# A change to a kernel

A Trainium2 kernel in raw Bass. Each change is traced through the code before it is run; then its result is given, and at the end why.

## The inputs

From the reference program:

~~~python
D_MODEL = 1024
BATCH = 1
SEQ = 256
DEPTH = 1
GRID_W = 64
CTX_LEN = 256
EPS = 1e-6
N_MOD = 6
D_HY = 512
HY_ORDER = 2
HY_BANDS = 16
HY_EMB = 1 + 2 * HY_BANDS
HY_FFN = 64
HY_DECAY_TARGET = 1e-2
HY_FAST_PCT = 0.3
HY_SLOW_PCT = 1.5
NA_HEADS = 8
HEAD_DIM = 64
D_NA = NA_HEADS * HEAD_DIM
WIN_ROWS = 8
WIN_COLS = 16
ROPE_THETA = 10000.0
NEG_INF = -1e30
PEER_HEADS = 8
PEER_N_KEYS = 128
PEER_N_EXPERTS = PEER_N_KEYS * PEER_N_KEYS
PEER_TOPK = 16
PEER_D_KEY = 256
PEER_D_HALF = PEER_D_KEY // 2
PEER_BLOCK = 128
COL_HY = 0
COL_Q = COL_HY + 3 * D_HY
COL_K = COL_Q + D_NA
COL_V = COL_K + D_NA
COL_G_HY = COL_V + D_NA
COL_G_NA = COL_G_HY + D_MODEL
N_PROJ = COL_G_NA + D_MODEL
DEPTH_2 = 2
N_HEADS = 8
HEAD_DIM_2 = 128
N_KV_HEADS = 2
Q_PER_KV = N_HEADS // N_KV_HEADS
ATTN_WIDTH = N_HEADS * HEAD_DIM_2
KV_WIDTH = N_KV_HEADS * HEAD_DIM_2
IDX_HEADS = 8
IDX_DIM = 64
TOPK_MAX = 256
Q_BLOCK = 128
ROPE_THETA_2 = 500000.0
ROPE_FRACTION = 4
SSD_EXPAND = 2
SSD_HEAD_DIM = 64
def setup_inputs(seed=0):
    out = dict(first_inputs(seed))
    for name, value in second_inputs(seed + 1).items():
        if name != "x":
            out[name + "_2"] = value
    return out
def setup_inputs(seed=0):
    import zlib
    import numpy as np
    out = dict(_drawn_inputs(seed))
    spreads = {}
    factors = {'q_norm_g': 5.428,
     'k_norm_g': 4.98,
     'na_rpb': 13.408,
     'ssd_conv_b_2': 4.934,
     'ssd_norm_w_2': 3.517,
     'ffn_conv_b_2': 5.364,
     'norm_final_w_2': 8.05,
     'hy_sin_freq': 3.373,
     'norm_ffn_w_2': 4.513}
    for name, (base, spread) in spreads.items():
        noise = np.random.default_rng([zlib.crc32(name.encode()), seed]).standard_normal(out[name].shape)
        drawn = base * np.exp(spread * noise) if base else spread * noise
        out[name] = jnp.asarray(drawn.astype(out[name].dtype))
    for name, factor in factors.items():
        out[name] = (out[name] * factor).astype(out[name].dtype)
    return out
~~~

## The kernel

This version passes the check below. Parts that the changes do not touch are left out, as marked.

~~~python
import math
from contextlib import ExitStack
import numpy as np
import concourse.bass as bass
from concourse import mybir
from concourse.alu_op_type import AluOpType as ALU
ACT = mybir.ActivationFunctionType
F32 = mybir.dt.float32
F32R = mybir.dt.float32r
I32 = mybir.dt.int32
U32 = mybir.dt.uint32
AX = mybir.AxisListType.X
P = 128
SEQ, D = 256, 1024
TT = SEQ // P
KD = D // P
# ... lines 17 to 29 left out
FFN = 2816
FT = FFN // P
CHUNK = 1024
RING = 6
SPLIT_RING = 4
GLU_RING = 8
# ... lines 36 to 60 left out
    for p_ in pos:
# ... lines 62 to 75 left out
    L = SEQ
# ... lines 77 to 107 left out
def pack(parts):
    at, where = 0, {}
# ... lines 110 to 113 left out
def lay_out(i):
# ... lines 115 to 184 left out
    up = i["ffn_w_up_2"].reshape(LAYERS, D, 2, FT // 2, 2 * P).transpose(0, 1, 3, 2, 4).reshape(LAYERS, D, 2 * FFN)
# ... lines 186 to 191 left out
    bank, before, held, r = {}, {}, [0] * BANKS, 0
# ... lines 193 to 203 left out
        bank[(name, i)], before[(name, i)] = b, held[b]
# ... lines 205 to 208 left out
    add = lambda name, n=1, first=0: g.extend((name, first + i) for i in range(n))
# ... lines 210 to 255 left out
        L = f"L{l}."
# ... lines 257 to 283 left out
FIRST_CHUNKS, CONTEXT_AT, SPECTRA_AT = 3, (3, 4, 5, 6), (7, 9)
# ... lines 285 to 292 left out
def weight_order(turn):
# ... lines 294 to 307 left out
    two = lambda j: (2 * j, 2 * j + 1)
# ... lines 309 to 318 left out
    at = len(w)
# ... lines 320 to 322 left out
    for n in reversed(range(LATE_DOTS)):
        w.insert(at + LATE_AT[n], ("w_adaT", None, ADA_DOTS - LATE_DOTS + n, CHUNK, turn[LATE_AFTER[n]] + 1, True, False))
    for m in range(16):
        w.append(("w_pq", None, m, CHUNK, turn[("pq", m)] + 1, True, True))
    for l in range(LAYERS):
        L = f"L{l}."
# ... lines 329 to 334 left out
        rows("w2_ps", L + "ps", 2, two, 8, l=l)
        rows("w2_o", L + "wo", 2, two, l=l, last_by_tile=True)
        for c in range(FT // 2 + 1):
            if c < FT // 2:
                w.extend(("w2_up", l, 4 * c + m, CHUNK, turn[(L + "up", 4 * c + m)] + 1, True, True) for m in range(4))
            for k in range(2 * c - 2, 2 * c):
                if k >= 0:
                    last = k == FT - 1
                    done = ("dn", 3) if c == FT // 2 else ("up", 4 * c + 3)
                    w.append(("w2_dn", l, k, CHUNK, turn[(L + done[0], done[1])] + (last or c < FT // 2), last, True))
# ... lines 345 to 347 left out
        self.eng, self.steps, self.n, self.last = eng, steps, 0, None
# ... lines 349 to 352 left out
    def reaches(self, ins, sem, value):
        ins.then_inc(sem, 1)
        self.last = (sem, value)
    def settle(self):
        self.eng.wait_ge(*self.last)
def build(nc, d, where, out):
    ctx = ExitStack()
    sb = lambda n, cols, rows=P, dt=F32: ctx.enter_context(nc.sbuf_tensor(n, [rows, cols], dt))
    order = psum_order()
    turn = {g: n for n, g in enumerate(order)}
    assert len(turn) == len(order)
    bank_of, before_of = psum_banks(order)
    wplan = weight_order(turn)
    split_chunks = [c for c, w in enumerate(wplan) if w[6]]
    split_turn = {c: n for n, c in enumerate(split_chunks)}
    inner_turn = {c: n for n, c in enumerate(c for c, w in enumerate(wplan) if not w[5])}
    SPLIT_OUT = ("nao", "mT") + tuple(f"L{l}.{n}" for l in range(LAYERS) for n in ("hTt", "o", "yT", "mT", "fT"))
    hi_turn = {g: n for n, g in enumerate(g for g in order if g[0] in SPLIT_OUT)}
    wring = ctx.enter_context(nc.sbuf_tensor("wring", [P, RING, CHUNK], F32))
    with nc.sbuf_tensor("pair_rows", [P, 4 * SPLIT_RING * CHUNK], F32) as pair_rows:
# ... lines 373 to 380 stand in the diff
    consts, cols = sb("consts", n_c), sb("cols", n_v)
    dve_junk = sb("dve_junk", D)
    small = sb("small_values", 1024)
    ARENA = 24520
    arena = sb("arena", ARENA)
    psum = ctx.enter_context(nc.psum_tensor("psum", [P, BANKS, 512], F32))
    def K(name):
        a, n = where["consts"][name]
        return consts[:, a:a + n]
    def V(name, j=0, n=1):
        a, _ = where["cols"][name]
        return cols[:, a + j:a + j + n]
    def area(at, *shape):
        n = int(np.prod(shape))
        assert at + n <= ARENA, (at, n)
        ap = arena[:, at:at + n]
        if len(shape) == 2:
            ap = ap.rearrange("p (a b) -> p a b", b=shape[1])
        if len(shape) == 3:
            ap = ap.rearrange("p (a b c) -> p a b c", b=shape[1], c=shape[2])
        return ap
    def sm(at, n):
        return small[:, at:at + n]
# ... lines 404 to 426 left out
    def S(name):
        if name not in sems:
            sems[name] = ctx.enter_context(nc.semaphore(name))
        return sems[name]
# ... lines 431 to 439 left out
    for n_, c_ in enumerate(split_chunks):
        who = "vector" if wplan[c_][0] in ("w2_up", "w2_dn") or 0 <= c_ - second_block < 2 else "pool"
# ... lines 442 to 444 left out
        who, count = low_turn[n]
        return (lo_ready_v if who == "vector" else lo_ready), count
    dot_turn = {c: n for n, c in enumerate(c for c, w in enumerate(wplan) if w[0] == "w_adaT")}
# ... lines 448 to 475 left out
    def bank(name, i):
        return psum[:, bank_of[(name, i)], :]
    def wait_filled(eng, name, i):
        due(eng, name, i)
        eng.wait_ge(psum_filled, turn[(name, i)] + 1)
    def read_value(name, i):
        return bank_read[bank_of[(name, i)]], before_of[(name, i)] + 1
    def wait_read(eng, name, i):
        due(eng, name, i)
        eng.wait_ge(*read_value(name, i))
# ... lines 486 to 528 left out
    HY_AT, NA_AT = KD, KD + HY_T
# ... lines 530 to 590 left out
    batch_from = {a_: q for q, (a_, _) in enumerate(batches)}
# ... lines 592 to 599 left out
    def split_freed(at):
        return picks_in[8 + at // PAIR][-1] + 1
    def split_rows_freed(at):
        return split_freed(2 * SPLIT_RING * CHUNK + at)
# ... lines 604 to 606 left out
    dot_junk = [dve_junk[:], area(A_CTX + 16 + 2 * BATCH * P, D)]
# ... lines 608 to 617 left out
    AT_AT = KD
# ... lines 619 to 625 left out
    acs_rows = nc.dram_tensor("acs_rows", (LAYERS, 64 * P), F32).ap()
    def decay_rows(l, i, half):
        first = (32 * (i % TT) + HPG * (i // TT) + 4 * half) * P
        return acs_rows[l:l + 1, first:first + 4 * P].to_broadcast([P, 4 * P])
    st = area(12032, 4, 512)
    zs = area(14080, TT, SSD_INNER)
    xbcT = area(18176, 24, SEQ)
    sig2 = area(18176, TT, 2048)
    merged2 = area(8448, TT, D)
    GLU_AT = KD
    conv_o = area(5632, 8, SEQ)
    final_w = area(12032, D)
    amax2, asum2, ainv2 = sm(12, 8), sm(20, 8), sm(28, 8)
    x64, u64, v64 = sm(40, 64), sm(104, 64), sm(168, 64)
    dtb, alog, dskip = sm(244, 64), sm(308, 64), sm(372, 64)
    SCALE2 = HD2 ** -0.5
    def index_heads(b_):
        if b_ < 2:
            return 0, P, list(range(b_, IDX_HEADS, 2))
        first = 4 * ((b_ - 2) // 2) + b_ % 2
        return 1, SEQ, [first, first + 2]
    MAGIC = 1.5 * 2.0 ** 23
    C1, C2_, C3 = 6.28125, 0.0019350051879882812, 3.0199159819e-07
    BIG = lambda l: f"L{l}."
    def row_b(name, a, n):
        return d[name][0:1, a:a + n].to_broadcast([P, n])
    block = ctx.enter_context(nc.Block())
# ... lines 653 to 658 left out
    def _(sp):
        for c, (name, l, i, n, *_) in enumerate(wplan):
# ... lines 661 to 672 left out
            src = d[name][i] if l is None else d[name][l, i]
# ... lines 674 to 676 left out
    def _(pe):
        state = {"turn": 0, "chunk": 0}
        def open_(name, i, early=False):
            if not early:
                assert turn[(name, i)] == state["turn"], (name, i, order[state["turn"]])
                state["turn"] += 1
            if before_of[(name, i)]:
                pe.wait_ge(bank_read[bank_of[(name, i)]], before_of[(name, i)])
            return bank(name, i)
        def close(ins):
            ins.then_inc(psum_filled, 1)
        def take(name, l=None):
            while state["chunk"] in dot_turn:
                state["chunk"] += 1
            c = state["chunk"]
            assert wplan[c][:2] == (name, l), (wplan[c], name, l)
            state["chunk"] += 1
            if c not in split_turn:
                pe.wait_ge(weights_in[c % RING], 16 * (c // RING + 1))
                return wring[:, c % RING, :]
            n, width = split_turn[c], wplan[c][3]
            pe.wait_ge(*low_done(n))
            return w_hi[:, n % SPLIT_RING, 0:width], w_lo[:, n % SPLIT_RING, 0:width]
        def chunk_used(ins):
# ... lines 701 to 722 stand in the diff
            if last_by_tile:
                k_parts -= 2
            for kp in range(k_parts):
                if before and kp == k_parts // 2:
                    before()
                if later and kp == k_parts - 1:
                    later()
                if ready:
                    for k in range(nk * kp, nk * kp + nk):
                        ready(k)
                w = take(name, l)
                for n, g in enumerate(outs):
                    last = kp == k_parts - 1 and not last_by_tile
                    m = rows_mm(o[n], srcs[n] + nk * kp, nk, g[1] % 2, w, 512, kp == 0, last)
                    if last:
                        close(m)
                if not last:
                    chunk_used(m)
            if last_by_tile:
                two = [take(name, l), take(name, l)]
                for n, g in enumerate(outs):
                    for j, w in enumerate(two):
                        m = rows_mm(o[n], srcs[n] + nk * (k_parts + j), nk, g[1] % 2, w, 512, False, j == 1)
                        if j == 0 and n == len(outs) - 1:
                            m.then_inc(weights_used, 1)
                    close(m)
            if early:
                state["turn"] += len(outs)
# ... lines 751 to 759 stand in the diff
                n = s.shape[0]
                m = nc.tensor.transpose(o[0:s.shape[-1], j * n:(j + 1) * n], s, ident[0:n, 0:n])
            close(m)
        tile = lambda t: slice(t * P, (t + 1) * P)
        def tiles_turned(name, n):
            o = []
            for t in range(TT):
                for k in range(KD):
                    if not t:
                        o.append(open_(name, k))
# ... lines 770 to 772 left out
                    if t:
                        close(m)
        def ada_columns(ci):
            wait_read(pe, "ada", ci)
            o = open_("adaT", ci)
# ... lines 778 to 780 left out
            close(m)
        def ada(ch):
            o = open_("ada", ch)
            for kk in range(KD):
                if kk % 2 == 0:
                    w = take("w_ada")
                wk = w[:, kk % 2 * 512:kk % 2 * 512 + 512]
                m = mm(o[0:2, :], cT[:, kk, :], wk, kk == 0, kk == KD - 1)
                if kk % 2 and kk < KD - 1:
                    chunk_used(m)
            close(m)
# ... lines 792 to 794 left out
        for i in range(3):
# ... lines 796 to 801 left out
            o = open_("mlp", i)
# ... lines 803 to 805 left out
            close(mm(o[0:64, 0:SEQ], HW(f"f{i + 1}")[0:64, :], rhs, True, True))
# ... lines 807 to 809 left out
        for i in FILTER_ORDER:
            o = open_("filter", i)
            t, j = i // 4, i % 4
            close(mm(o, mlp_h[0:64, tile(t)], HW("f4")[0:64, j * 512:(j + 1) * 512], True, True))
        ada_columns(3)
        pe.wait_ge(S("hyc_in"), 16)
        for o_ in range(2):
            pe.wait_ge(S("filters_ready"), o_ + 1)
            for i in range(4):
                o = open_("dftf", 4 * o_ + i)
                f, kind = i % 2, i // 2
                for t in range(TT):
                    m = mm(o, HC3("dft_s" if kind else "dft_c", SEQ)[:, t, tile(f)],
                           filt[:, t, 2 * o_ + kind, :], t == 0, t == TT - 1)
                close(m)
            o = open_("nyq", o_)
            for t in range(TT):
                m = mm(o[0:1, :], HC("alt")[:, t:t + 1], filt[:, t, 2 * o_, :], t == 0, t == TT - 1)
            close(m)
        o = open_("absum", 0)
        for o_ in range(2):
            pe.wait_ge(S("abs_added"), o_ + 1)
            for j in range(4):
                m = mm(o[:, 4 * o_ + j:4 * o_ + j + 1], abs_sum[:, o_, tile(j)], ones[:, 0:1], o_ + j == 0, o_ + j == 4)
        close(m)
        pe.wait_ge(S("scaled"), 1)
        for k in range(KD):
            transposes("hT0", k, [xs0[:, t, tile(k)] for t in range(TT)])
        ws = [take("w_in_hy") for _ in range(FIRST_CHUNKS)]
        first = [open_("zhy", m_) for m_ in range(FIRST_CHUNKS)]
# ... lines 840 to 847 stand in the diff
            feature_mm("w_in_hy", None, "zhy", m_)
            if m_ in CONTEXT_AT:
                for k in context_ks(m_):
                    transposes("hcT", k, [xc[:, t, tile(k)] for t in range(TT)])
            if m_ in SPECTRA_AT:
                n = SPECTRA_AT.index(m_)
                wait_read(pe, "absum", 0)
                o = open_("rrow", n)
                for j in range(4):
                    m = mm(o[:, tile(j)], rcol[:, 4 * n + j:4 * n + j + 1].to_broadcast([P, P]), ident, j == 0, j == 3)
                close(m)
# ... lines 859 to 863 left out
        for o_ in range(2):
            for t in range(TT):
                wait_read(pe, "vrow" if o_ == 0 else "yrow", t)
            for i in range(4):
                f, kind = i // 2, i % 2
                o = open_("spec", 4 * o_ + i)
                for t in range(TT):
                    m = mm(o, HC3("dft_i" if kind else "dft_c", SEQ)[:, t, tile(f)], vrow[:, t, :],
                           t == 0, t == TT - 1)
                close(m)
            columns_of_rows("w_in", None, [("zqkv", 2 + 4 * o_ + n) for n in range(4)], [0, 0, KD, KD])
            pe.wait_ge(S("product_ready"), 2 * o_ + 2)
            for m_ in range(HY_T):
                o = open_("conv", 4 * o_ + m_)
                for f in range(2):
                    mm(o[:, 0:SEQ], prod_r[:, f, tile(m_)], HC3("idft_r", SEQ)[:, f, :], f == 0, False)
                    m = mm(o[:, 0:SEQ], prod_i[:, f, tile(m_)], HC3("idft_i", SEQ)[:, f, :], False, f == 1)
                close(m)
# ... lines 882 to 894 left out
        def na_scores(h):
            p_, s_ = h // 2, slice(64 * (h % 2), 64 * (h % 2) + 64)
            for t in range(TT):
                o = open_("nas", 2 * h + t)
                q = naqT[s_, p_, tile(t)]
                mm(o[:, 0:SEQ], q, naqT[s_, 4 + p_, :], True, False)
                close(mm(o[:, SEQ:2 * SEQ], q, nakcT[s_, p_, :], False, True))
# ... lines 902 to 905 left out
        def na_out(h):
            for t in range(TT):
                wait_read(pe, "nap", 2 * h + t)
            o = open_("nao", h)
            p_ = h // 2
            for j in range(4):
                v = qkv[:, j, D + p_ * P:D + (p_ + 1) * P] if j < 2 else kvc[:, j - 2, 512 + p_ * P:512 + (p_ + 1) * P]
                m = mm(o[:, 0:SEQ], v, napT[:, j, :], j == 0, j == 3)
            close(m)
        gate_banks = []
        def half_gates(h):
            c, part = (h - 1) // 2, (h - 1) % 2
# ... lines 918 to 929 left out
        def branch_columns(name, first, half):
            at_ = (HY_AT, NA_AT)[first // 4]
# ... lines 932 to 944 left out
        def gate_rows(name, first, part):
            pe.wait_ge(S("ada_cols"), part)
# ... lines 947 to 962 left out
        columns_of_rows("w_out", None, [("wout", 0), ("wout", 1)], [0, 0], early=True,
                        before=lambda: merged_turned("mT", merged, 1, 2), ready=lambda k: wait_read(pe, "mT", k))
# ... lines 965 to 971 left out
        for q_ in range(4):
            for m_ in range(4 * q_, 4 * q_ + 4):
                feature_mm("w_pq", None, "pq", m_, None if m_ else lambda k: pe.wait_ge(S("modulated_lo"), 2 * KD + k + 1))
# ... lines 975 to 990 left out
        def first_columns(l, second_tile):
            L, ws = f"L{l}.", []
# ... lines 993 to 1027 left out
        for l in range(LAYERS):
# ... lines 1029 to 1082 left out
            def attended(t):
                for b_ in range(2 * t + 2):
                    wait_read(pe, L + "p", 2 * t + b_)
                for c in range(KVH):
# ... lines 1087 to 1090 left out
                    close(m)
# ... lines 1092 to 1096 left out
            def decay_sums():
                pe.wait_ge(S("adt_ready"), l + 1)
                o = open_(L + "acs", 0)
                for c in range(TT):
                    mm(o[:, 32 * c:32 * c + 32], upto, adt[:, 32 * c:32 * c + 32], c == 0, False)
                close(mm(o[:, 64:96], ones, adt[:, 0:32], False, True))
# ... lines 1103 to 1115 left out
            for c in range(TT):
                o = open_(L + "cb", c)
                for g in range(4):
                    m = mm(o[:, tile(g)], xbcT[:, 16 + g, tile(c)], xbcT[:, 20 + g, tile(c)], g == 0, g == 3)
                close(m)
            wait_read(pe, L + "Brow", 0)
            def states():
                pe.wait_ge(S("xdec_ready"), l + 1)
                for g in range(4):
                    close(mm(open_(L + "st", g), Brow[:, tile(g)], Xdec[:, 512 * g:512 * g + 512], True, True))
            def ssd_out(i):
                g, c = i // TT, i % TT
                pe.wait_ge(S("decay_ready"), 8 * l + i + 1)
                o = open_(L + "y", i)
                for h in range(HPG):
                    m = mm(o[:, SSD_P * h:SSD_P * (h + 1)], Lm[:, i % 2, tile(h)],
                           Xdt[:, c, 512 * g + SSD_P * h:512 * g + SSD_P * (h + 1)], h == 0, h == HPG - 1)
                close(m)
                if c:
                    wait_read(pe, L + "st", g)
                    close(mm(open_(L + "yo", i), xbcT[:, 20 + g, tile(c)], st[:, g, :], True, True))
# ... lines 1137 to 1148 left out
            columns_of_rows("w2_ps", l, [(L + "ps", 0), (L + "ps", 1)], [0, 0], 8,
                            ready=lambda k: wait_read(pe, L + "yT", k))
            columns_of_rows("w2_ps", l, [(L + "ps", 2), (L + "ps", 3)], [0, 0], 8, early=True,
                            before=lambda: merged_turned(L + "mT", merged2, 0, 3 + 2 * l))
            columns_of_rows("w2_o", l, [(L + "wo", 0), (L + "wo", 1)], [0, 0], early=True,
                            before=lambda: merged_turned(L + "mT", merged2, 1, 4 + 2 * l),
                            ready=lambda k: wait_read(pe, L + "mT", k))
            columns_of_rows("w2_o", l, [(L + "wo", 2), (L + "wo", 3)], [0, 0], last_by_tile=True)
            tiles_turned(L + "fT", 1 + 2 * l)
            for c in range(FT // 2 + 1):
                if c == 1:
                    down = [open_(L + "dn", n, early=True) for n in range(4)]
                if c < FT // 2:
                    for m_ in range(4):
                        feature_mm("w2_up", l, L + "up", 4 * c + m_,
                                   None if 4 * c + m_ else lambda k: wait_read(pe, L + "fT", k))
                if c == FT // 2:
                    pe.wait_ge(S("glu_ready"), FT * l + FT)
                    last_two = [take("w2_dn", l), take("w2_dn", l)]
                    for n in DOWN_ORDER:
                        for k, w in zip((FT - 2, FT - 1), last_two):
                            m = rows_mm(down[n], GLU_AT + k % GLU_RING, 1, n % 2, w, 512, False, k == FT - 1,
                                        at=512 * (n // 2))
                            if k == FT - 2 and n == 3:
                                m.then_inc(weights_used, 1)
                        close(m)
                    break
                for k in range(2 * c - 2, 2 * c) if c else ():
                    w = take("w2_dn", l)
                    pe.wait_ge(S("glu_ready"), FT * l + k + 1)
                    for n in range(4):
                        m = rows_mm(down[n], GLU_AT + k % GLU_RING, 1, n % 2, w, 512, k == 0, False,
                                    at=512 * (n // 2))
# ... lines 1182 to 1184 left out
    def _(act):
        a = Progress(act, S("scalar_steps"))
        A = nc.scalar.activation
# ... lines 1188 to 1191 left out
        def weights_high(n, c):
# ... lines 1193 to 1198 left out
            a.reaches(A(w_hi[:, n % SPLIT_RING, 0:width], wring[:, c % RING, 0:width], ACT.Copy), hi_ready, n + 1)
        streams[id(act)] = SplitStream(weights_high)
        def read_high(name, i, out_, in_, **kw):
            wait_filled(act, name, i)
            a.reaches(A(out_, in_, ACT.Copy, **kw), S("read_high"), hi_turn[(name, i)] + 1)
        def read_out(name, i, out_, in_, func=ACT.Copy, **kw):
            wait_filled(act, name, i)
            a.reaches(A(out_, in_, func, **kw), *read_value(name, i))
        def norm_std(n, srcs):
            for s_, v in enumerate(srcs):
# ... lines 1209 to 1212 left out
        def norm_tiles(n, halves, ready):
            a.done(A(lnw[:, 0:1], K("epscol"), ACT.Sqrt))
            summed = []
            for i in halves:
                c, t = i // 2, i % 2
                half = slice(512 * c, 512 * c + 512)
                second = t in summed
                ready(i)
                part = ss[:, 2 + t:3 + t] if second else ss[:, t:t + 1]
                a.done(A(xs[:, t, half], x[:, t, half], ACT.Square, accum_out=part))
                a.settle()
                if second:
                    a.reaches(A(std[:, t:t + 1], part, ACT.Sqrt, scale=1.0 / D, bias=mean_half[:, t:t + 1]),
                             S("tile_std"), 2 * n + t + 1)
                else:
                    a.done(A(mean_half[:, t:t + 1], part, ACT.Identity, scale=1.0 / D, bias=K("epscol")))
                    summed.append(t)
        def queries_high():
            act.wait_ge(S("ada_cols"), 1)
            for k in range(KD):
                wait_filled(act, "hfT", k)
                a.reaches(A(a_hi[:, k, :], bank("hfT", k)[:, 0:SEQ], ACT.Identity, scale=mod_a[:, 2, k:k + 1],
                            bias=ada_col[:, 8 + k:9 + k]), S("modulated_hi"), 2 * KD + k + 1)
        def modulated_high(n, ks):
            for k in ks:
                wait_read(act, ("hT0", "hcT")[n], k)
                at_ = KD * (n % 2) + k
# ... lines 1240 to 1275 left out
        for m_ in range(12):
# ... lines 1277 to 1283 left out
        def squares(part):
            for t in range(TT):
                wait_read(act, "zqkv", 2 * part + t)
                a.reaches(A(na_sq[:, t, :], qkv[:, t, 512 * part:512 * part + 512], ACT.Square), S("na_squares"),
                          2 * part + t + 1)
        def norm_roots(part, at, n):
            act.wait_ge(S("na_sumsq"), part + 1)
# ... lines 1291 to 1415 left out
        for l in range(LAYERS):
# ... lines 1417 to 1450 left out
            for b_ in range(6):
                wait_filled(act, L + "is", b_)
# ... lines 1453 to 1458 left out
            def exponentials(t, first):
# ... lines 1460 to 1469 left out
                act.sem_inc(S("exp2"), 1)
# ... lines 1471 to 1506 left out
            for half in range(2):
                act.dma_start(dve_junk[:, 512 * half:512 * half + 512], decay_rows(l, 0, half)
                              ).then_inc(S(f"decay_rows_in{half}"), 16)
            for i in range(SSD_G * TT):
# ... lines 1511 to 1513 left out
                for half in range(2):
                    rows = dve_junk[:, 512 * half:512 * half + 512]
# ... lines 1516 to 1544 left out
            for g in range(SSD_G):
                for t in range(TT):
                    xg = X[:, t, 512 * g:512 * g + 512]
                    ins = A(xg, xg, ACT.Copy, scale=ginv[:, 4 * t + g:4 * t + g + 1])
# ... lines 1549 to 1554 left out
            for k in range(KD):
                if k % 4 == 0:
                    weights_upto(act, *(("w2_o", l, 4) if k else ("w2_ps", l, 14)))
                read_high(L + "mT", k, a_hi[:, k, :], bank(L + "mT", k)[:, 0:SEQ])
            def half_read(i):
                if i == 0:
                    weights_upto(act, "w2_o", l, 7)
                wait_read(act, L + "wo", i)
            norm_tiles(1 + 2 * l, range(4), half_read)
            scaled_high(L + "fT", KD, f"ffnw{l}")
            def glu_high(c):
                for m_ in range(2):
                    i = 2 * c + m_
                    act.wait_ge(S("glu_value"), FT * l + i + 1)
                    a.reaches(A(a_hi[:, GLU_AT + i % GLU_RING, :], conv_o[:, c % 2 * 4 + 2 + m_, :], ACT.Copy),
                              S("glu_high"), FT * l + i + 1)
            for c in range(FT // 2):
                for m_ in range(4):
                    n, col = 4 * c + m_, 2 * c + m_ if m_ < 2 else FT + 2 * c + m_ - 2
                    wait_filled(act, L + "up", n)
                    if c >= 2:
                        act.wait_ge(S("glu_ready"), FT * l + 2 * (c - 2) + 2)
                    a.reaches(A(conv_o[:, c % 2 * 4 + m_, :], bank(L + "up", n)[:, 0:SEQ], ACT.Identity,
                                bias=V(f"fcb{l}", col), scale=V(f"fcw{l}", 2 * 2 * FT + col)),
                              S("first_tap"), 2 * FT * l + n + 1)
                    if m_ == 0 and c:
                        glu_high(c - 1)
                    if m_ >= 2:
                        i = 2 * c + m_ - 2
                        act.wait_ge(S("gate_conv"), FT * l + i + 1)
                        o = conv_o[:, c % 2 * 4 + m_ - 2, :]
                        a.reaches(A(o, o, ACT.Silu), S("gate_silu"), FT * l + i + 1)
            weights_upto(act, "w2_dn", l, FT - 1)
            glu_high(FT // 2 - 1)
# ... lines 1589 to 1595 left out
    def _(dve):
        v = Progress(dve, S("vector_steps"))
        T = nc.vector
        def weights_low(n, c):
# ... lines 1600 to 1605 left out
            v.reaches(T.tensor_tensor(w_lo[:, r, 0:width], wring[:, c % RING, 0:width], w_hi[:, r, 0:width].bitcast(F32),
                                      ALU.subtract), *low_done(n))
        streams[id(dve)] = SplitStream(weights_low)
        def readv(name, i, ins):
            v.reaches(ins, *read_value(name, i))
        def norm_scale(n, srcs, dsts):
# ... lines 1612 to 1615 left out
            for i, (s_, o) in enumerate(zip(srcs, dsts)):
# ... lines 1617 to 1620 left out
        def tiles_scaled(n, tiles=range(TT)):
            for t in tiles:
# ... lines 1623 to 1625 left out
                for half in range(2):
                    hs = slice(512 * half, 512 * half + 512)
                    v.reaches(T.tensor_scalar(xs[:, t, hs], x[:, t, hs], rinv[:, t:t + 1], None, ALU.mult),
                             S("tile_scaled"), 4 * n + 2 * t + half + 1)
        def modulated(n, name, s_, ks):
            def low(k):
                dve.wait_ge(S("modulated_hi"), KD * n + k + 1)
                at_ = KD * (n % 2) + k
                v.reaches(T.tensor_tensor(a_lo[:, at_, :], modT[n][:, k, :], a_hi[:, at_, :].bitcast(F32),
                                          ALU.subtract), S("modulated_lo"), KD * n + k + 1)
            ks = list(ks)
            for j, k in enumerate(ks):
                wait_filled(dve, name, k)
                readv(name, k, T.tensor_scalar(modT[n][:, k, :], bank(name, k)[:, 0:SEQ], mod_a[:, s_, k:k + 1],
# ... lines 1640 to 1664 left out
        def read_low(name, i, hi, lo, in_, scale=None):
            wait_filled(dve, name, i)
            dve.wait_ge(S("read_high"), hi_turn[(name, i)] + 1)
            if scale is None:
                ins = T.tensor_tensor(lo, in_, hi.bitcast(F32), ALU.subtract)
            else:
                ins = T.scalar_tensor_tensor(out=lo, in0=in_, scalar=scale, in1=hi.bitcast(F32), op0=ALU.mult,
# ... lines 1672 to 1675 left out
        def ts(o, a_, s1, s2, op0, op1=None):
# ... lines 1677 to 1719 left out
        def even_and_odd(o_):
            for t in range(TT):
                fw, bw, part = filt[:, t, 2 * o_, :], filt[:, t, 2 * o_ + 1, :], dve_junk[:, 0:512]
# ... lines 1723 to 1778 left out
        for m_ in range(12):
# ... lines 1780 to 1801 left out
        def gated_parts(at_, value, gate, sem, n):
# ... lines 1803 to 1805 left out
            v.reaches(T.tensor_tensor(a_lo[:, at_, :], value, a_hi[:, at_, :].bitcast(F32), ALU.subtract), sem, n)
# ... lines 1807 to 1826 left out
        def attention_queries():
# ... lines 1828 to 1830 left out
            dve.sem_inc(S("na_sumsq"), 1)
# ... lines 1832 to 1837 left out
            dve.sem_inc(S("queries_ready"), 1)
        def attention_keys():
# ... lines 1840 to 1847 left out
            dve.sem_inc(S("na_sumsq"), 1)
# ... lines 1849 to 1858 left out
            dve.sem_inc(S("na_rows"), 1)
# ... lines 1860 to 1898 left out
        def na_low(h):
            s_, at_ = slice(64 * (h % 2), 64 * (h % 2) + 64), NA_AT + h // 2
# ... lines 1901 to 1951 left out
        v.reaches(T.scalar_tensor_tensor(out=mod_a[:, 2, :], in0=ada_col[:, 16:24], scalar=1.0, in1=V("g2n", 0, 8),
                                        op0=ALU.add, op1=ALU.mult), S("ada_cols"), 1)
        late_dot("nao", NA_HEADS - 1)
        dve.wait_ge(S("sig_ready"), 8)
        for n in range(8):
# ... lines 1957 to 1962 left out
            else:
                readv("mix", n, T.tensor_tensor(sg, bank("mix", n), sg, ALU.mult))
                v.settle()
                ins = T.tensor_tensor(mg, mg, sg, ALU.add)
# ... lines 1967 to 2010 left out
        def pick(g):
            wait_read(dve, "ps", g // 2)
# ... lines 2013 to 2065 left out
        for _ in pick(0):
# ... lines 2067 to 2073 left out
        for _ in pick(1):
# ... lines 2075 to 2111 left out
        def first_low(l, t, quarters_):
            for q in quarters_:
# ... lines 2114 to 2116 left out
                for j in range(2):
                    k, ts_ = 2 * q + j, slice(t * P, (t + 1) * P)
                    ins = T.scalar_tensor_tensor(out=a_lo[:, k, ts_], in0=bank(name, i)[:, j * P:(j + 1) * P],
# ... lines 2120 to 2135 left out
        def conv_in(name, i, o, wcol, bcol, taps, stride, col):
            wait_filled(dve, name, i)
            ps = bank(name, i)[:, 0:SEQ]
            ts(o, ps, V(wcol, stride * (taps - 1) + col), V(bcol, col), ALU.mult, ALU.add)
            for j in range(1, taps):
                v.settle()
                ins = T.scalar_tensor_tensor(out=o[:, j:SEQ], in0=ps[:, 0:SEQ - j],
# ... lines 2143 to 2148 left out
        for l in range(LAYERS):
# ... lines 2150 to 2175 left out
            dve.sem_inc(S("roped"), 1)
            for m_ in range(24):
                conv_in(L + "xbc", m_, xbcT[:, m_, :], f"scw{l}", f"scb{l}", 4, 24, m_)
                dve.sem_inc(S("xconv"), 1)
# ... lines 2180 to 2186 left out
            def index_scores(t):
# ... lines 2188 to 2190 left out
                for h in range(IDX_HEADS):
                    b_ = next(b_ for b_ in held if h in index_heads(b_)[2])
                    at = index_heads(b_)[2].index(h)
                    dve.wait_ge(S("relued"), 6 * l + b_ + 1)
                    v.settle()
                    ins = T.scalar_tensor_tensor(out=sc, in0=bank(L + "is", b_)[:, at * n_keys:(at + 1) * n_keys],
# ... lines 2197 to 2202 left out
            def best_keys(t, r0, r1):
                n_keys = P * (t + 1)
                sc, sw = isc[:, t, 0:n_keys], iscw[:, t, 0:n_keys]
                for r in range(r0, r1):
                    a_, b_ = (sc, sw) if r % 2 == 0 else (sw, sc)
# ... lines 2208 to 2247 left out
            t2_, p_ = dve_junk[:, 0:64], dve_junk[:, 64:128]
# ... lines 2249 to 2270 left out
            def attended_low(t):
                for c in range(KVH):
                    at_ = slice(AT_AT + 4 * c, AT_AT + 4 * c + 4)
                    tok = slice(t * P, (t + 1) * P)
# ... lines 2275 to 2283 left out
            dve.sem_inc(S("acs_ready"), 1)
# ... lines 2285 to 2310 left out
            def ssd_y(i):
# ... lines 2312 to 2314 left out
                readv(L + "y", i, T.tensor_tensor(xv, xv, bank(L + "y", i), ALU.add))
                if c:
# ... lines 2317 to 2320 left out
                    readv(L + "yo", i, T.tensor_tensor(xv, xv, tmp, ALU.add))
# ... lines 2322 to 2342 left out
            for n in range(8):
                name, src, m_ = ("pa", 0, n) if n < 4 else ("ps", 1, n - 4)
# ... lines 2345 to 2350 left out
                if src == 0:
                    readv(L + name, m_, T.tensor_tensor(mg, bank(L + name, m_), sg, ALU.mult))
                else:
                    readv(L + name, m_, T.tensor_tensor(sg, bank(L + name, m_), sg, ALU.mult))
                    v.settle()
                    ins = T.tensor_tensor(mg, mg, sg, ALU.add)
                    if t:
                        v.reaches(ins, S("merged"), 3 + 2 * l + c)
                        for k in range(4 * c, 4 * c + 4):
                            read_low(L + "mT", k, a_hi[:, k, :], a_lo[:, k, :], bank(L + "mT", k)[:, 0:SEQ])
                    else:
                        v.done(ins)
            def residual(name, halves):
                for i in halves:
# ... lines 2365 to 2367 left out
                    readv(name, i, T.tensor_tensor(xv, xv, bank(name, i), ALU.add))
            residual(L + "wo", range(4))
            tiles_scaled(1 + 2 * l)
            scaled_low(L + "fT", range(KD), f"ffnw{l}")
            def glu_parts(c):
                for m_ in range(2):
                    i = 2 * c + m_
                    at_, value = GLU_AT + i % GLU_RING, conv_o[:, c % 2 * 4 + 2 + m_, :]
                    dve.wait_ge(S("glu_high"), FT * l + i + 1)
                    v.reaches(T.tensor_tensor(a_lo[:, at_, :], value, a_hi[:, at_, :].bitcast(F32), ALU.subtract),
                              S("glu_ready"), FT * l + i + 1)
            for c in range(FT // 2):
                for m_ in range(4):
                    n, col = 4 * c + m_, 2 * c + m_ if m_ < 2 else FT + 2 * c + m_ - 2
                    o, ps = conv_o[:, c % 2 * 4 + m_, :], bank(L + "up", n)[:, 0:SEQ]
                    wait_filled(dve, L + "up", n)
                    dve.wait_ge(S("first_tap"), 2 * FT * l + n + 1)
                    for j in (1, 2):
                        ins = T.scalar_tensor_tensor(out=o[:, j:SEQ], in0=ps[:, 0:SEQ - j],
                                                     scalar=V(f"fcw{l}", 2 * FT * (2 - j) + col), in1=o[:, j:SEQ],
                                                     op0=ALU.mult, op1=ALU.add)
                        if j == 1:
                            v.done(ins)
                            v.settle()
                    readv(L + "up", n, ins)
                    v.settle()
                    if m_ < 2:
                        dve.sem_inc(S("gate_conv"), 1)
                    if m_ == 0 and c:
                        glu_parts(c - 1)
                for m_ in range(2):
                    i = 2 * c + m_
                    value = conv_o[:, c % 2 * 4 + 2 + m_, :]
                    dve.wait_ge(S("gate_silu"), FT * l + i + 1)
                    v.reaches(T.tensor_tensor(value, value, conv_o[:, c % 2 * 4 + m_, :], ALU.mult),
                              S("glu_value"), FT * l + i + 1)
            glu_parts(FT // 2 - 1)
# ... lines 2405 to 2419 left out
    def _(pool):
        wait_filled(pool, "ada", 1)
        pool.dma_start(xc, d["ctx"].rearrange("p (a b) -> p a b", b=D)).then_inc(S("ctx_in"), 16)
        pool.dma_start(qk_g, row_b("qk_g", 0, 2 * HD)).then_inc(S("qk_g_in"), 16)
        def weights_low(n, c):
# ... lines 2425 to 2433 left out
            nc.gpsimd.tensor_tensor(w_lo[:, r, 0:half], wring[:, c % RING, 0:half],
                                    w_hi[:, r, 0:half].bitcast(F32), ALU.subtract)
            nc.gpsimd.tensor_tensor(w_lo[:, r, half:width], wring[:, c % RING, half:width],
                                    w_hi[:, r, half:width].bitcast(F32), ALU.subtract).then_inc(lo_ready, 1)
# ... lines 2438 to 2442 left out
        for h in range(NA_HEADS):
# ... lines 2444 to 2447 left out
            if h == 1:
# ... lines 2449 to 2451 left out
                pool.dma_start(dve_junk[:], row_b("c_row", 0, D)).then_inc(S("c_row_in"), 16)
                for part in range(2):
                    pool.dma_start(bias_gate[part], row_b("b_in_row", 3 * D_HY + 1536 + part * D, D)
# ... lines 2455 to 2460 left out
        for n in range(PICKS):
# ... lines 2462 to 2471 left out
            if n == 13:
                wait_filled(pool, "ps", 7)
# ... lines 2474 to 2498 left out
~~~

## The check

Each version is built for the chip and then run in the instruction-level simulator with its race detector on. The run must end, and the outputs must be finite and agree with the reference within bounds. A version can fail by a data race, a semaphore race, a deadlock, NaN or inf, wrong values, a read of memory that it has not written, or a refusal by the build. The simulator fills memory that was never written with NaN and refuses most reads of bytes that still belong to an earlier tile. The race detector takes semaphore waits and drains, with what follows from them, as order. Queue order serves between TensorE's matmuls and transposes, except in the row-tile case below; on another engine it does not order a compute instruction's write after an earlier compute instruction's read, whatever the distance. It also counts as data races, when nothing orders them, two engines on one PSUM bank and 32-partition quadrant, reads included; two matmuls from different row tiles of one tiling mode into one bank and quadrant; and two Pool instructions in which different Q7 cores both read or both write the same 16 partitions, the cores being counted from each operand's start partition. A wait on an engine's compute instruction covers its earlier compute instructions. Most reads of SBUF or PSUM bytes last written under another tensor's name are refused, padding included.

## Change 1, to the kernel above

~~~diff
--- before.py
+++ after.py
@@ -373,8 +373,8 @@
         pass
     w_hi = ctx.enter_context(nc.sbuf_tensor("w_hi", [P, SPLIT_RING, CHUNK], F32R))
     w_lo = ctx.enter_context(nc.sbuf_tensor("w_lo", [P, SPLIT_RING, CHUNK], F32R))
-    a_hi = ctx.enter_context(nc.sbuf_tensor("a_hi", [P, 2 * KD, SEQ], F32R))
-    a_lo = ctx.enter_context(nc.sbuf_tensor("a_lo", [P, 2 * KD, SEQ], F32R))
+    a_parts = ctx.enter_context(nc.sbuf_tensor("a_parts", [P, 2, 2 * KD, SEQ], F32R))
+    a_hi, a_lo = a_parts[:, 0], a_parts[:, 1]
     x = ctx.enter_context(nc.sbuf_tensor("x_rows", [P, TT, D], F32))
     n_c = sum(n for _, n in where["consts"].values())
     n_v = sum(n for _, n in where["cols"].values())
@@ -701,22 +701,21 @@
             assert not wplan[state["chunk"] - 1][5]
             ins.then_inc(weights_used, 1)
         mm = lambda o, a, b, start, stop: nc.tensor.matmul(o, a, b, start=start, stop=stop, skip_group_check=True)
-        def product(o, w_part, a_part, k0, nk, lhs_is_a, start, stop, ready=None):
+        def rows_product(o, w, a0, nk, t, at, n, start, stop):
+            W = w[0].shape[-1] // nk
             for k in range(nk):
-                if ready:
-                    ready(k)
-                pairs = ((w_hi, a_hi), (w_lo, a_hi), (w_hi, a_lo))
-                if not lhs_is_a:
-                    pairs = ((w_hi, a_hi), (w_hi, a_lo), (w_lo, a_hi))
-                for p_, (wt, at_) in enumerate(pairs):
-                    w_, a_ = w_part(wt, k), a_part(at_, k0 + k)
-                    m = mm(o, a_ if lhs_is_a else w_, w_ if lhs_is_a else a_, start and k == 0 and p_ == 0,
-                           stop and k == nk - 1 and p_ == 2)
+                cols_k, tok = slice(k * W + at, k * W + at + n), slice(t * P, (t + 1) * P)
+                mm(o, a_hi[:, a0 + k, tok], w[0][:, cols_k], start and k == 0, False)
+                mm(o, a_hi[:, a0 + k, tok], w[1][:, cols_k], False, False)
+                m = mm(o, a_lo[:, a0 + k, tok], w[0][:, cols_k], False, stop and k == nk - 1)
             return m
+        def feature_product(o, w, k, start, stop):
+            cols_k = slice(k * P, (k + 1) * P)
+            twice = o[:, 0:SEQ].unsqueeze(1).to_broadcast([P, 2, SEQ])
+            mm(o[:, 0:SEQ], w[1][:, cols_k], a_hi[:, k, :], start, False)
+            return mm(twice, w[0][:, cols_k], a_parts[:, :, k, :], False, stop)
         def rows_mm(o, a0, nk, t, w, n, start=True, stop=True, at=0):
-            W = w[0].shape[-1] // nk
-            part = lambda wt, k: w[wt is w_lo][:, k * W + at:k * W + at + n]
-            return product(o, part, lambda at_, k: at_[:, k, t * P:(t + 1) * P], a0, nk, True, start, stop)
+            return rows_product(o, w, a0, nk, t, at, n, start, stop)
         def columns_of_rows(name, l, outs, srcs, k_parts=4, nk=2, before=None, early=False,
                             ready=None, later=None, last_by_tile=False):
             o = [open_(*g, early=early) for g in outs]
@@ -751,9 +750,11 @@
         def feature_mm(name, l, out_, i, ready=None):
             w = take(name, l)
             o = open_(out_, i)
-            part = lambda wt, k: w[wt is w_lo][:, k * P:(k + 1) * P]
-            close(product(o[:, 0:SEQ], part, lambda at_, k: at_[:, k, :], 0, KD, False, True, True,
-                          ready))
+            for k in range(KD):
+                if ready:
+                    ready(k)
+                m = feature_product(o, w, k, k == 0, k == KD - 1)
+            close(m)
         def transposes(name, i, srcs):
             o = open_(name, i)
             for j, s in enumerate(srcs):
@@ -840,8 +841,7 @@
         for k in range(KD):
             pe.wait_ge(S("modulated_lo"), k + 1)
             for m_, o in enumerate(first):
-                part = lambda wt, _: ws[m_][wt is w_lo][:, k * P:(k + 1) * P]
-                m = product(o[:, 0:SEQ], part, lambda at_, _: at_[:, k, :], k, 1, False, k == 0, k == KD - 1)
+                m = feature_product(o, ws[m_], k, k == 0, k == KD - 1)
                 if k == KD - 1:
                     close(m)
         for m_ in range(FIRST_CHUNKS, 12):
~~~

### Trace

1. Hunks in order.
 - Allocation: `a_hi` and `a_lo`, each `[P, 16, 256]` F32R, become views of one `a_parts [P, 2, 16, 256]`.
 - `product` is replaced by `rows_product`, which serves `rows_mm`, and by `feature_product`, which issues two matmuls per k. The second has a moving operand of `[P, 2, 256]` and an output `twice` with step 0.
 - `feature_mm`: the k loop with `ready(k)` moves inline, and `close(m)` follows it.
 - First `zhy` chunks: three open banks, fed for k = 0..7 by `feature_product`.
 No semaphore name, ring size or bank plan is changed.

2. Space. Before: 2 × 16 × 256 × 4 = 32768 bytes per partition. After: 2 × 16 × 256 × 4 = 32768 bytes. Growth is 0, and no other size in the allocation hunk changes.

3. Do the views name the same halves for writers and readers? `a_parts[:, 0]` is offset 0 and `a_parts[:, 1]` is offset 4096 elements, each `[P, 16, 256]`. ScalarE writes `a_hi[:, k, :]`. VectorE writes `a_lo[:, at_, :]` and reads `a_hi[:, at_, :].bitcast(F32)`. `a_parts[:, :, k, :]` for k = 3 covers elements 768..1023 and 4864..5119: hi row 3 and lo row 3. For k = 7 it covers 1792..2047 and 5888..6143. The writes through `a_hi` and `a_lo` both go under the one tensor name, so joining the two views brings no read under another name. Partitions come from dim 0, and the later steps are 4096 and 1 inside the tensor's 8192-element row.

4. `rows_product`. `take` returns `(w_hi slice, w_lo slice)`, so `w[0]` is high and `w[1]` low. The old order was (hi, a_hi), (lo, a_hi), (hi, a_lo), and the new lines give the same order. With nk = 2, W = 512, at = 0: k = 0 uses columns 0..511 and k = 1 uses 512..1023. `start` falls on the first matmul of k = 0 and `stop` on the third of k = 1. For the down product nk = 1, W = 1024, at = 512 × (n // 2): columns 0..511 or 512..1023. The last matmul is returned, so `close` and `chunk_used` attach as before. `a0 + k` reaches `GLU_AT + 7` = 15, the last row.

5. Removed waits. The old `product` called `ready(k)` before the three matmuls. `rows_mm` never passed `ready`, and `columns_of_rows` calls it itself. `feature_mm` calls it ahead of `feature_product`. The first-chunk loop keeps `pe.wait_ge(S("modulated_lo"), k + 1)`. No wait is lost.

6. `a_lo` is now read in the second matmul of each k, formerly also the second, and it is streamed together with `a_hi`. Is lo row k complete then? For `zhy`, `modulated_lo` is incremented by the subtraction that writes `a_lo` row k, and that instruction waited for `modulated_hi` ≥ k + 1. For `pq`, `ready` waits for 2·KD + k + 1, values 17..24. For `up`, `wait_read(pe, L + "fT", k)` is the wait; the body of `scaled_low` is left out, yet the same wait at the same place already guarded both halves. Later output tiles follow on the same engine and inherit the order.

7. Does the combined read touch rows being written at the same time? At k = 0 of the first `zhy` chunk it reads hi 0 and lo 0, while ScalarE may write hi 1 and VectorE lo 1. These bytes lie between the two runs but are not named by the pattern. During the GLU phase `up` reads rows 0..7 while glu parts write rows 8..15. These are disjoint element by element.

8. Operand rules for the merged matmul. The stationary operand is 128 columns of F32R. The moving operand is 2 × 256 = 512 columns, at the limit of 512. The output also counts 512 elements but spans 256 fp32 columns, 1 KiB in one bank. All operands are F32R and the output is fp32 PSUM. Shapes `[P, 2, 256]` agree.

9. The arithmetic of `twice`. Output column j is addressed at stream positions j and 256 + j. Wanted: w_lo·a_hi + w_hi·a_hi + w_hi·a_lo. The k = 0 first matmul has `start` true, clears the zero region, and writes columns 0..255, setting their bits. The merged matmul has start false. As the Trainium skill's PSUM page describes accumulation, a matmul without `first_mm` adds the current output element wherever the bit is set. Position j adds w_hi·a_hi, and position 256 + j adds w_hi·a_lo to the same word. The tensor engine page has one column streamed per cycle and results emerging one column per cycle, so the visits are 256 columns apart.

10. Could the second visit use the old value, losing w_hi·a_hi? That would be grossly wrong. The warning against naming a destination element twice is stated for DMA, where several engines write; the Trainium skill does not say that a matmul output may or may not repeat an element. The per-element rule supports two additions, but no line settles the evaluation of a repeated output. This stays the open risk. `start` never falls on the repeated pattern: for k = 0 it is on the plain matmul.

11. Middle and last k. k = 4: both matmuls have start false and stop false. k = 7: the merged one has `stop` true and is returned, so `psum_filled` rises once per group. In the first-chunk loop the three groups `zhy` 0, 1, 2 stay open at once. The bank plan is unchanged, and each group issues `start` only at k = 0, as before.

12. Neighbours. Weight slots are released by waits on `psum_filled` or `weights_used`, each attached to the last matmul, which still reads `w_hi`. `w_lo` is read earlier in each k. MATMULs complete in program order, so the increment covers both.

13. Weighing. Layout, waits, start/stop flags and indices close. Summation order alters only fp32 rounding. The riskiest new access is `mm(twice, ...)`. `mm(o[:, 0:SEQ], w[1]..., start, False)` sets the bits first, and the element-by-element accumulate rule then gives both terms. If that access failed, every feature product would lose its main term and the values would be wrong. The forecast is a pass, with that reservation.

Verdict before the run: it passes the check (chance of passing: 62 in 100).

### Result

The version was refused by the build.

~~~text
AssertionError: Matmult output 0 (psum): the access pattern [[4096, 128], [0, 2], [1, 256]] ([step, count] pairs, steps in elements) names some elements more than once. No semaphore wait can go between two writes of one instruction, and bass does not define which of them stays (an accumulating DMA loses additions). Name each element once, or split the instruction into several, each waiting for the one before to complete.
  line 676, in build: @block.tensor
  line 844, in _: m = feature_product(o, ws[m_], k, k == 0, k == KD - 1)
  line 716, in feature_product: return mm(twice, w[0][:, cols_k], a_parts[:, :, k, :], False, stop)
  line 703, in <lambda>: mm = lambda o, a, b, start, stop: nc.tensor.matmul(o, a, b, start=start, stop=stop, skip_group_check=True)
~~~

## Why change 1 failed

Another version passed the same check. Against the failing version:

~~~diff
--- before.py
+++ after.py
@@ -634,6 +634,7 @@
     merged2 = area(8448, TT, D)
     GLU_AT = KD
     conv_o = area(5632, 8, SEQ)
+    up_sum = dve_junk[:].rearrange("p (m n) -> p m n", n=SEQ)
     final_w = area(12032, D)
     amax2, asum2, ainv2 = sm(12, 8), sm(20, 8), sm(28, 8)
     x64, u64, v64 = sm(40, 64), sm(104, 64), sm(168, 64)
@@ -701,21 +702,22 @@
             assert not wplan[state["chunk"] - 1][5]
             ins.then_inc(weights_used, 1)
         mm = lambda o, a, b, start, stop: nc.tensor.matmul(o, a, b, start=start, stop=stop, skip_group_check=True)
-        def rows_product(o, w, a0, nk, t, at, n, start, stop):
+        def product(o, w_part, a_part, k0, nk, lhs_is_a, start, stop, ready=None):
+            for k in range(nk):
+                if ready:
+                    ready(k)
+                pairs = ((w_hi, a_hi), (w_lo, a_hi), (w_hi, a_lo))
+                if not lhs_is_a:
+                    pairs = ((w_hi, a_hi), (w_hi, a_lo), (w_lo, a_hi))
+                for p_, (wt, at_) in enumerate(pairs):
+                    w_, a_ = w_part(wt, k), a_part(at_, k0 + k)
+                    m = mm(o, a_ if lhs_is_a else w_, w_ if lhs_is_a else a_, start and k == 0 and p_ == 0,
+                           stop and k == nk - 1 and p_ == 2)
+            return m
+        def rows_mm(o, a0, nk, t, w, n, start=True, stop=True, at=0):
             W = w[0].shape[-1] // nk
-            for k in range(nk):
-                cols_k, tok = slice(k * W + at, k * W + at + n), slice(t * P, (t + 1) * P)
-                mm(o, a_hi[:, a0 + k, tok], w[0][:, cols_k], start and k == 0, False)
-                mm(o, a_hi[:, a0 + k, tok], w[1][:, cols_k], False, False)
-                m = mm(o, a_lo[:, a0 + k, tok], w[0][:, cols_k], False, stop and k == nk - 1)
-            return m
-        def feature_product(o, w, k, start, stop):
-            cols_k = slice(k * P, (k + 1) * P)
-            twice = o[:, 0:SEQ].unsqueeze(1).to_broadcast([P, 2, SEQ])
-            mm(o[:, 0:SEQ], w[1][:, cols_k], a_hi[:, k, :], start, False)
-            return mm(twice, w[0][:, cols_k], a_parts[:, :, k, :], False, stop)
-        def rows_mm(o, a0, nk, t, w, n, start=True, stop=True, at=0):
-            return rows_product(o, w, a0, nk, t, at, n, start, stop)
+            part = lambda wt, k: w[wt is w_lo][:, k * W + at:k * W + at + n]
+            return product(o, part, lambda at_, k: at_[:, k, t * P:(t + 1) * P], a0, nk, True, start, stop)
         def columns_of_rows(name, l, outs, srcs, k_parts=4, nk=2, before=None, early=False,
                             ready=None, later=None, last_by_tile=False):
             o = [open_(*g, early=early) for g in outs]
@@ -750,10 +752,17 @@
         def feature_mm(name, l, out_, i, ready=None):
             w = take(name, l)
             o = open_(out_, i)
+            part = lambda wt, k: w[wt is w_lo][:, k * P:(k + 1) * P]
+            close(product(o[:, 0:SEQ], part, lambda at_, k: at_[:, k, :], 0, KD, False, True, True,
+                          ready))
+        def feature_halves(name, l, out_, i, ready=None):
+            w = take(name, l)
+            o = open_(out_, i)
             for k in range(KD):
                 if ready:
                     ready(k)
-                m = feature_product(o, w, k, k == 0, k == KD - 1)
+                mm(o.rearrange("p (a b) -> p a b", b=SEQ), w[0][:, k * P:(k + 1) * P], a_parts[:, :, k, :], k == 0, False)
+                m = mm(o[:, 0:SEQ], w[1][:, k * P:(k + 1) * P], a_hi[:, k, :], False, k == KD - 1)
             close(m)
         def transposes(name, i, srcs):
             o = open_(name, i)
@@ -841,7 +850,8 @@
         for k in range(KD):
             pe.wait_ge(S("modulated_lo"), k + 1)
             for m_, o in enumerate(first):
-                m = feature_product(o, ws[m_], k, k == 0, k == KD - 1)
+                part = lambda wt, _: ws[m_][wt is w_lo][:, k * P:(k + 1) * P]
+                m = product(o[:, 0:SEQ], part, lambda at_, _: at_[:, k, :], k, 1, False, k == 0, k == KD - 1)
                 if k == KD - 1:
                     close(m)
         for m_ in range(FIRST_CHUNKS, 12):
@@ -1160,8 +1170,8 @@
                     down = [open_(L + "dn", n, early=True) for n in range(4)]
                 if c < FT // 2:
                     for m_ in range(4):
-                        feature_mm("w2_up", l, L + "up", 4 * c + m_,
-                                   None if 4 * c + m_ else lambda k: wait_read(pe, L + "fT", k))
+                        feature_halves("w2_up", l, L + "up", 4 * c + m_,
+                                       None if 4 * c + m_ else lambda k: wait_read(pe, L + "fT", k))
                 if c == FT // 2:
                     pe.wait_ge(S("glu_ready"), FT * l + FT)
                     last_two = [take("w2_dn", l), take("w2_dn", l)]
@@ -1568,13 +1578,22 @@
                     act.wait_ge(S("glu_value"), FT * l + i + 1)
                     a.reaches(A(a_hi[:, GLU_AT + i % GLU_RING, :], conv_o[:, c % 2 * 4 + 2 + m_, :], ACT.Copy),
                               S("glu_high"), FT * l + i + 1)
+            def up_half(n):
+                wait_filled(act, L + "up", n)
+                if n >= 4:
+                    act.wait_ge(S("taps_done"), 2 * FT * l + n - 3)
+                a.reaches(A(up_sum[:, n % 4, :], bank(L + "up", n)[:, SEQ:2 * SEQ], ACT.Copy), S("up_half"),
+                          2 * FT * l + n + 1)
             for c in range(FT // 2):
+                up_half(4 * c)
                 for m_ in range(4):
                     n, col = 4 * c + m_, 2 * c + m_ if m_ < 2 else FT + 2 * c + m_ - 2
-                    wait_filled(act, L + "up", n)
+                    if m_ < 3:
+                        up_half(n + 1)
+                    act.wait_ge(S("up_summed"), 2 * FT * l + n + 1)
                     if c >= 2:
                         act.wait_ge(S("glu_ready"), FT * l + 2 * (c - 2) + 2)
-                    a.reaches(A(conv_o[:, c % 2 * 4 + m_, :], bank(L + "up", n)[:, 0:SEQ], ACT.Identity,
+                    a.reaches(A(conv_o[:, c % 2 * 4 + m_, :], up_sum[:, n % 4, :], ACT.Identity,
                                 bias=V(f"fcb{l}", col), scale=V(f"fcw{l}", 2 * 2 * FT + col)),
                               S("first_tap"), 2 * FT * l + n + 1)
                     if m_ == 0 and c:
@@ -2376,21 +2395,30 @@
                     dve.wait_ge(S("glu_high"), FT * l + i + 1)
                     v.reaches(T.tensor_tensor(a_lo[:, at_, :], value, a_hi[:, at_, :].bitcast(F32), ALU.subtract),
                               S("glu_ready"), FT * l + i + 1)
+            def up_added(n):
+                wait_filled(dve, L + "up", n)
+                dve.wait_ge(S("up_half"), 2 * FT * l + n + 1)
+                part = up_sum[:, n % 4, :]
+                v.reaches(T.tensor_tensor(part, bank(L + "up", n)[:, 0:SEQ], part, ALU.add), *read_value(L + "up", n))
+                v.settle()
+                dve.sem_inc(S("up_summed"), 1)
             for c in range(FT // 2):
+                up_added(4 * c)
                 for m_ in range(4):
                     n, col = 4 * c + m_, 2 * c + m_ if m_ < 2 else FT + 2 * c + m_ - 2
-                    o, ps = conv_o[:, c % 2 * 4 + m_, :], bank(L + "up", n)[:, 0:SEQ]
-                    wait_filled(dve, L + "up", n)
+                    o, part = conv_o[:, c % 2 * 4 + m_, :], up_sum[:, n % 4, :]
+                    if m_ < 3:
+                        up_added(n + 1)
                     dve.wait_ge(S("first_tap"), 2 * FT * l + n + 1)
                     for j in (1, 2):
-                        ins = T.scalar_tensor_tensor(out=o[:, j:SEQ], in0=ps[:, 0:SEQ - j],
+                        ins = T.scalar_tensor_tensor(out=o[:, j:SEQ], in0=part[:, 0:SEQ - j],
                                                      scalar=V(f"fcw{l}", 2 * FT * (2 - j) + col), in1=o[:, j:SEQ],
                                                      op0=ALU.mult, op1=ALU.add)
                         if j == 1:
                             v.done(ins)
-                            v.settle()
-                    readv(L + "up", n, ins)
-                    v.settle()
+                        else:
+                            v.reaches(ins, S("taps_done"), 2 * FT * l + n + 1)
+                        v.settle()
                     if m_ < 2:
                         dve.sem_inc(S("gate_conv"), 1)
                     if m_ == 0 and c:
~~~

The build stops at the first `feature_product` call, in the `zhy` loop. The lines at fault are `twice = o[:, 0:SEQ].unsqueeze(1).to_broadcast([P, 2, SEQ])` and the matmul that takes `twice` as its output. The broadcast puts a dimension of step 0 and count 2 before the 256 columns. The message prints this as `[[4096, 128], [0, 2], [1, 256]]`: 4096 is one PSUM row (8 banks × 512), 128 the partitions. The pattern lists 512 elements per partition over only 256 distinct ones, so each is named twice. The rule comes from the message: an output must name each element once, because no semaphore wait fits between two writes of one instruction.

The repair removes the repeated output. `zhy` and `pq` return to `product`, with three matmuls per k into `o[:, 0:SEQ]`. For `up`, `feature_halves` keeps the 512-column moving operand but writes `o.rearrange("p (a b) -> p a b", b=SEQ)`, two separate halves of the bank. `up_half` copies the second half into `up_sum`, and `up_added` adds the first half to it, ordered by `up_half`, `up_summed` and `taps_done`. This cures the fault: every element is named once, and the sum is made explicitly on VectorE.

On a chip. The build refuses this version, so no program exists and nothing reaches a chip.

The trace in hindsight. Step 10 found the place and asked the right question, then left it as a reservation: "no line settles the evaluation of a repeated output". Step 9 had already computed that column j is visited at stream positions j and 256 + j, which is a repeated destination inside one instruction. It applied the accumulate rule, which describes how an output element meets its bit, as if it permitted an output pattern that revisits elements. Step 8 checked element count, bank span, dtype and shape, and even wrote down 512 elements over 256 columns, but did not conclude that the output elements are not distinct. `to_broadcast` on the written operand, giving 2 × 256 names for 256 columns, showed this before the run. Step 10 also limited the DMA warning to its several engines, although its stated reason, that no wait can go between two writes of one DMA, carries over to one instruction. Step 13 then expected wrong values at worst and did not weigh a refusal by the build. Step 7 has a slip that does not change its conclusion: hi row 1 (elements 256..511) lies between the two runs read at k = 0, but lo row 1 (4352..4607) lies after the second run, 4096..4351. The remaining steps on layout, waits and flags are not contradicted by this result, since the version was refused before it could be run.

To carry over. When a change puts a broadcast or step-0 dimension on an instruction's output, compare the elements named with the distinct elements. If they differ, expect the builder to refuse it, even for an accumulating matmul.
